# A change to a kernel

A Trainium2 kernel in raw Bass. Each change is traced through the code before it is run; then its result is given, and at the end why.

## The inputs

From the reference program:

~~~python
D_MODEL = 1024
BATCH = 1
SEQ = 256
DEPTH = 2
GRID_W = 64
CTX_LEN = 256
N_EVEN = (DEPTH + 1) // 2
N_ODD = DEPTH // 2
MLA_HEADS = 8
QK_NOPE_DIM = 64
QK_ROPE_DIM = 32
QK_HEAD_DIM = QK_NOPE_DIM + QK_ROPE_DIM
V_HEAD_DIM = 64
Q_LORA_RANK = 384
KV_LORA_RANK = 256
QK_SCALE = QK_HEAD_DIM ** -0.5
ROPE_BASE = 10000.0
BLOCK_Q = 128
CONV_GROUPS = 8
CONV_GROUP_DIM = 64
CONV_DIM = CONV_GROUPS * CONV_GROUP_DIM
CONV_WIDTH = 3
CONV_OFFSET = Q_LORA_RANK + KV_LORA_RANK + QK_ROPE_DIM
IN_PROJ_DIM = CONV_OFFSET + 3 * CONV_DIM
MIX_OUT_DIM = MLA_HEADS * V_HEAD_DIM + CONV_DIM
FOURIER_GROUPS = 4
FOURIER_GROUP_DIM = D_MODEL // FOURIER_GROUPS
D_FF = ((8 * D_MODEL + 3 * 256 - 1) // (3 * 256)) * 256
EPS = 1e-6
POOL_WINDOWS = (2, 4, 8, 16)
POOL_GROUP = 64
POOL_WIDTH = POOL_GROUP * len(POOL_WINDOWS)
ATTN_HEADS = 4
ATTN_HEAD_DIM = 64
ATTN_WIDTH = ATTN_HEADS * ATTN_HEAD_DIM
IDX_HEADS = 8
IDX_DIM = 64
TOPK_MAX = 256
Q_BLOCK = 128
HGRN_HEADS = 4
HGRN_EXPAND = 128
def setup_inputs(seed=0):
    out = dict(first_inputs(seed))
    for name, value in second_inputs(seed + 1).items():
        if name != "x":
            out[name + "_2"] = value
    return out
def setup_inputs(seed=0):
    import zlib
    import numpy as np
    out = dict(_drawn_inputs(seed))
    spreads = {}
    factors = {'ctx': 3.344,
     'norm2_g': 3.248,
     'q_norm_g': 8.0,
     'kv_norm_g': 8.0,
     'q_gain': 8.0,
     'k_gain': 8.0,
     'b_ada_2': 4.918,
     'pool_scale_2': 8.0,
     'hgrn_lb_2': 8.0,
     'hgrn_norm_g_2': 28.252,
     'rel_bias_2': 2.987}
    for name, (base, spread) in spreads.items():
        noise = np.random.default_rng([zlib.crc32(name.encode()), seed]).standard_normal(out[name].shape)
        drawn = base * np.exp(spread * noise) if base else spread * noise
        out[name] = __import__('jax').numpy.asarray(drawn.astype(out[name].dtype))
    for name, factor in factors.items():
        out[name] = (out[name] * factor).astype(out[name].dtype)
    return out
~~~

## The kernel

This version passes the check below. Parts that the changes do not touch are left out, as marked.

~~~python
from contextlib import ExitStack
import numpy as np
import concourse.bass as bass
from concourse import mybir
ALU = mybir.AluOpType
ACT = mybir.ActivationFunctionType
F32 = mybir.dt.float32
AX = mybir.AxisListType.X
P = 128
T = 256
D = 1024
KD = D // P
TT = T // P
FF = 2816
KF = FF // P
DEPTH = 2
MLA_H, NOPE, ROPE, VD = 8, 64, 32, 64
QKD = NOPE + ROPE
QL, KVL = 384, 256
KQ, KKV = QL // P, KVL // P
CONV = 512
KC = CONV // P
QK_SCALE = QKD ** -0.5
AH, IH = 4, 8
TOPK = 64
BUCKETS, MAX_DIST = 32, 128
HH = 4
KEY_MAX = float(np.float32(1.0 - 1e-6))
ALPHA = (2 * DEPTH) ** 0.25
IDX_SCALE = (64 ** -0.5) * (IH ** -0.5)
AT_SCALE = 64 ** -0.5
TAKEN, UNSEEN = -3.3e38, -3.0e38
SUBS = ["mla", "ffn", "fourier", "ffn", "ffn", "mix", "ffn", "ffn", "mix", "ffn"]
FIRST2 = 4
MODC = 3 * D
ADA_C = 128
ADA_N = MODC // ADA_C
FIRST_N = 12
FIRST_SLOTS = 6
SLOTS = 3
SLOT = 4096
NBANK = 3
HF, HQ, QI, KI, AQ, AK, HG = 0, 4, 8, 12, 13, 15, 17
NPROJ = 21
LEVELS = [64, 32, 16, 8, 4]
HEAD_ORDER = [0, 2, 1, 3]
GATES_AT = [3, 1, 1, 1, 1, 1, 1, 1, 1]
VC, NVEC = {}, 0
for _name, _n in (("norm_g", 32), ("q_norm", 3), ("kv_norm", 2), ("q_gain", 2), ("conv", 12), ("ln_g", 48),
                  ("ln_b", 48), ("pool_scale", 4), ("lb", 8), ("hgrn_norm", 8)):
    VC[_name] = NVEC
    NVEC += _n
SUM_IN = {0: 2, 1: 3, 3: 4, 4: 5, 5: 6, 6: 7, 7: 8, 8: 9}
FIRST_PHASE = {"mla": "in_a", "ffn": "w13", "fourier": "dft", "mix": "mproj"}
class Phase:
    def __init__(self, name, src, nb, cols, first, unit0, per):
        self.name, self.src, self.nb, self.cols, self.first = name, src, nb, cols, first
        self.unit0, self.per = unit0, per
def build(nc, I, out, stop=10, dbg=None):
    subs = SUBS[:stop]
    with ExitStack() as ctx:
        def sb(name, shape):
            return ctx.enter_context(nc.sbuf_tensor(name, shape, F32))
        def sem(name):
            return ctx.enter_context(nc.semaphore(name))
# ... lines 66 to 72 left out
        big = sb("big", [P, 24, T])
        proj = sb("proj", [P, 24, T])
        rec = sb("rec", [P, 16, T])
        tok = sb("tok", [P, TT, 1024])
        att = sb("att", [P, 8, T])
# ... lines 78 to 81 left out
        bias = sb("bias", [P, AH, TT, T])
        cols = sb("cols", [P, 3, KD])
        csil = sb("csil", [P, 3, KD])
        ada_b = sb("ada_b", [P, 10, 24])
        mod = sb("mod", [P, 24])
        modc = sb("modc", [P, 16])
        vec = sb("vec", [P, NVEC])
# ... lines 89 to 92 left out
        ident = sb("ident", [P, P])
        masks = sb("masks", [P, 6, P])
        causal = sb("causal", [P, TT, T])
        poolw = sb("poolw", [P, DEPTH, 2, 64])
        work = sb("work", [P, 2, T])
        top8 = sb("top8", [P, 16])
        lin = [ctx.enter_context(nc.psum_tensor(f"lin{i}", [P, 512], F32)) for i in range(NBANK)]
        pstat = ctx.enter_context(nc.psum_tensor("pstat", [P, 512], F32))
        pa = [ctx.enter_context(nc.psum_tensor(f"small_ps{i}", [P, 512], F32)) for i in range(4)]
        bias_rows = nc.dram_tensor("bias_rows", [AH, P * 512 + 512], F32, kind="Internal").ap()
# ... lines 103 to 108 left out
        s_first_products = sem("first_products")
# ... lines 110 to 171 left out
        s_rope_tables_used = sem("rope_tables_used")
        s_rotated = sem("rotated")
        s_row_exp = sem("row_exp")
        s_row_max = sem("row_max")
        s_rstd_made = sem("rstd_made")
        s_sigmoid_z = sem("sigmoid_z")
        s_silu = sem("silu")
        s_silu_c = sem("silu_c")
        s_silu_q_and_out_gate = sem("silu_q_and_out_gate")
        s_squares = sem("squares")
        s_sums_over_features = sem("sums_over_features")
        s_tables_dma = sem("tables_dma")
        s_weights_ready = sem("weights_ready")
        s_weights_turned = sem("weights_turned")
        s_weights_turned_taken = sem("weights_turned_taken")
        s_x_centred = sem("x_centred")
        s_x_dma = sem("x_dma")
        s_x_new = sem("x_new")
        s_x_scaled = sem("x_scaled")
        followed = {}
        def nth(eng, s, times=1):
            key = (str(eng.engine), s.num)
            followed[key] = followed.get(key, 0) + times * (16 if s.num in by_dma else 1)
            return followed[key]
        by_dma = {x.num for x in (s_bias_dma, s_bias_rows_dma, s_cols_dma, s_ctx_dma, s_result_dma, s_tables_dma, s_x_dma)}
        phases, takes, unit0, unit_end = [], [], {}, []
        count = {"a": 0, "d": 0}
        def phase(s, name, src, nb, width, units, taker):
            first = phases[-1].first + phases[-1].nb if phases else 0
            phases.append(Phase((s, name), src, nb, width, first, len(takes), units // nb))
            unit_end.extend(len(takes) + (b + 1) * (units // nb) for b in range(nb))
            unit0[s, name] = len(takes)
            for _ in range(units):
                count[taker] += 1
                takes.append((taker, count[taker]))
        nf = nm = 0
        for s, kind in enumerate(subs):
            if kind == "mla":
                phase(s, "in_a", I["w_in_a"], 1, 4096, 3, "a")
                phase(s, "in_b", I["w_in_b"], 1, 1280, 2, "a")
                phase(s, "in_c", I["w_in_c"], 3, 4096, 6, "a")
                phase(s, "uq", I["w_uq"], 1, KQ * MLA_H * QKD, 4, "a")
                phase(s, "ukv", I["w_ukv"], 1, 2048, 12, "a")
                phase(s, "wo", I["w_o"], 2, 4096, 8, "d")
# ... lines 216 to 222 left out
            else:
                phase(s, "mproj", I["mproj"][nm], 5, 4096, 10, "a")
                phase(s, "mlast", I["mlast"][nm], 1, 1088, 1, "a")
                phase(s, "mtok", I["mtok"][nm], 2, 4096, 4, "a")
                phase(s, "pool", I["poolm"], 1, 2048, 2, "a")
                phase(s, "gates", I["gates"][nm], 6, 4096, 12, "a")
                phase(s, "branch", I["branch"][nm], 2, 4096, 16, "d")
# ... lines 230 to 232 left out
        def blocks(eng, ph):
            whole = ph.nb // SLOTS if ph.nb >= 2 * SLOTS else 0
            if whole:
                with eng.Fori(0, whole) as i:
                    for j in range(SLOTS):
                        yield i, j
            for b in range(whole * SLOTS, ph.nb):
                yield b // SLOTS, b % SLOTS
        def taken(u):
            who, n = takes[u]
            return (s_taken_by_act if who == "a" else s_taken_by_dve), n
        def head_squares(n):
            return (xc, sq)[n % 8 // 4][0:QKD, 2 * (n % 4):2 * (n % 4) + 2]
        def first_slot(n):
            return n if n < FIRST_SLOTS else n % 3
        def first_weights(n):
            i = first_slot(n)
            w = (big, proj)[i // 3][:, 8 * (i % 3):8 * (i % 3) + 8].rearrange("p a b -> p (a b)")
            return w
        block = ctx.enter_context(nc.Block())
        @block.sync
        def _(sp):
            sp.dma_start(cols[:], I["cols"]).then_inc(s_cols_dma, 16)
            sp.dma_start(x[:], I["x"]).then_inc(s_x_dma, 16)
            sp.dma_start(rec[:, 8:16], I["ctx"]).then_inc(s_ctx_dma, 16)
            for dst, src in ((vec[:], I["vec"]), (ada_b[:], I["ada_b"]), (ident[:], I["ident"]),
                             (masks[:], I["masks"]), (causal[:], I["causal"]), (poolw[:], I["poolw"]),
                             (bias[0:QKD, 0], I["rope"]), (bias[0:QKD, 1, 0, 0:QKD], I["rot"]),
                             (sil[0:BUCKETS], I["onehot"]), (work[0:BUCKETS], I["relb"])):
                sp.dma_start(dst, src).then_inc(s_tables_dma, 16)
            def load_first(n):
                if n >= FIRST_SLOTS:
                    sp.wait_ge(s_first_products, n - (FIRST_SLOTS if n < 9 else 3) + 1)
                sp.dma_start(first_weights(n), I["ada_first"][n]).then_inc(s_ada_first_dma[first_slot(n)], 16)
            for n in range(9):
                load_first(n)
            def load(ph, i, j):
                n, slot = ph.first + j, (ph.first + j) % SLOTS
                if not isinstance(i, int):
                    sp.wait_ge(s_unit, i * SLOTS * ph.per + (ph.unit0 + (j + 1 - SLOTS) * ph.per))
                elif i * SLOTS + n >= SLOTS:
                    sp.wait_ge(s_unit, unit_end[i * SLOTS + n - SLOTS])
                sp.dma_start(ring[slot][:, 0:ph.cols], ph.src[i * SLOTS + j]).then_inc(s_weights[slot], 16)
            for ph in phases:
                whole = ph.nb // SLOTS if ph.nb >= 3 * SLOTS else 1
                for j in range(min(SLOTS, ph.nb)):
                    load(ph, 0, j)
                if whole > 1:
                    with sp.Fori(1, whole) as i:
                        for j in range(SLOTS):
                            load(ph, i, j)
                for b in range(whole * SLOTS, ph.nb):
                    load(ph, b // SLOTS, b % SLOTS)
                if ph.name == (0, "in_b"):
                    for n in range(9, FIRST_N):
                        load_first(n)
                if ph.name == (0, "wo"):
                    sp.wait_ge(s_rope_tables_used, nth(sp, s_rope_tables_used))
                    sp.wait_ge(s_bias_rows_dma, nth(sp, s_bias_rows_dma, AH))
                    for a in range(AH):
                        for tt in range(TT):
                            at = 255 - P * tt
                            src = bias_rows[a, at:at + P * 511].rearrange("(p s) -> p s", s=511)[:, 0:T]
                            sp.dma_start(bias[:, a, tt, :], src).then_inc(s_bias_dma, 16)
            if len(subs) > FIRST2:
                sp.wait_ge(s_x_new, nth(sp, s_x_new, KD * (len(subs) - FIRST2)))
            sp.wait_ge(*taken(len(takes) - 1))
            sp.dma_start(out, x[:]).then_inc(s_result_dma, 16)
            sp.wait_ge(s_result_dma, nth(sp, s_result_dma))
        @block.gpsimd
        def _(pool):
            def load(n):
                if n < ADA_N * (len(subs) - 1):
                    pool.dma_start(ada_ring[n % 2][:], I["ada"][n]).then_inc(s_ada_dma[n % 2], 16)
            load(0)
            load(1)
            pool.memset(ones[:], 1.0).then_inc(s_fills, 1)
            pool.memset(eps[:, 0:1], 1e-6).then_inc(s_fills, 1)
            pool.memset(eps[:, 1:2], 1e-5).then_inc(s_fills, 1)
            pool.wait_ge(s_silu_c, nth(pool, s_silu_c))
            def product(w, c, dst):
                cb = csil[:, c, :].unsqueeze(2).broadcast_to([P, KD, ADA_C])
                pool.tensor_tensor(w, w, cb, ALU.mult).then_inc(s_pool_chain, 1)
                pool.wait_ge(s_pool_chain, nth(pool, s_pool_chain))
                pool.tensor_tensor(w[:, 0:4], w[:, 0:4], w[:, 4:8], ALU.add).then_inc(s_pool_chain, 1)
                pool.wait_ge(s_pool_chain, nth(pool, s_pool_chain))
                pool.tensor_tensor(w[:, 0:2], w[:, 0:2], w[:, 2:4], ALU.add).then_inc(s_pool_chain, 1)
                pool.wait_ge(s_pool_chain, nth(pool, s_pool_chain))
                pool.tensor_tensor(dst, w[:, 0], w[:, 1], ALU.add).then_inc(s_pool_chain, 1)
                pool.wait_ge(s_pool_chain, nth(pool, s_pool_chain))
            for s in range(1, len(subs)):
                if s > 1:
                    pool.wait_ge(s_modulation_summed, nth(pool, s_modulation_summed))
                for b in range(ADA_N):
                    n = (s - 1) * ADA_N + b
                    pool.wait_ge(s_ada_dma[n % 2], (n // 2 + 1) * 16)
                    product(ada_ring[n % 2][:], 0 if s < FIRST2 else 2, ada_sum[:, b * ADA_C:(b + 1) * ADA_C])
                    load(n + 2)
                pool.sem_inc(s_ada_ready, 1)
        @block.scalar
        def _(act):
            A = nc.scalar.activation
            def take(u, pairs):
                act.wait_ge(s_unit, (u) + 1)
                for dst, lo, hi, p0, p1 in pairs:
                    src = lin[u % NBANK][p0:p1, lo:hi]
                    if len(dst.shape) == 3:
                        src = src.rearrange("p (a b) -> p a b", a=dst.shape[1])
                    ins = A(dst, src, ACT.Copy)
                ins.then_inc(s_taken_by_act, 1)
            act.wait_ge(s_cols_dma, nth(act, s_cols_dma))
# ... lines 344 to 347 left out
            def bias_rows_out():
                for a in range(AH):
                    act.wait_ge(s_bias_row_summed, nth(act, s_bias_row_summed))
                    rows = tok[:].rearrange("p a b -> p (a b)")[:, a * 512:(a + 1) * 512]
                    A(rows, pa[a][:], ACT.Copy).then_inc(s_bias_row_taken, 1)
                    act.wait_ge(s_bias_row_taken, nth(act, s_bias_row_taken))
                    act.dma_start(bias_rows[a, 0:P * 512].rearrange("(p s) -> p s", s=512), rows)\
                       .then_inc(s_bias_rows_dma, 16)
            def deviation(e=0):
                act.wait_ge(s_sums_over_features, nth(act, s_sums_over_features))
                A(sd[:], pstat[:, 0:T], ACT.Sqrt, scale=1.0 / D, bias=eps[:, e:e + 1]).then_inc(s_deviation, 1)
            def squares(dst, src, last_unit=None):
                for k in range(0, KD, 2):
                    if last_unit is not None:
                        act.wait_ge(*taken(last_unit - (KD - 1) + k + 1))
                    A(dst[:, k:k + 2], src[:, k:k + 2], ACT.Square).then_inc(s_squares, 1)
            def col(name, n=0):
                return vec[:, VC[name] + n:VC[name] + n + 1]
            def mix(s):
# ... lines 367 to 373 left out
                take(u + 15, [(work[:], 0, 512, 0, P)])
                A(rec[:, 0:4], proj[:, HF:HF + 4], ACT.Sigmoid, scale=-1.0).then_inc(s_sigmoid_z, 1)
                A(proj[:, HQ:HQ + 4], proj[:, HQ:HQ + 4], ACT.Silu).then_inc(s_act_chain, 1)
                act.wait_ge(s_act_chain, nth(act, s_act_chain))
                A(proj[:, HG:HG + 4], proj[:, HG:HG + 4], ACT.Silu).then_inc(s_silu_q_and_out_gate, 1)
                act.wait_ge(s_silu_q_and_out_gate, nth(act, s_silu_q_and_out_gate))
                act.wait_ge(s_key_capped, nth(act, s_key_capped))
                A(proj[:, HF:HF + 4], proj[:, HF:HF + 4], ACT.Ln, scale=-1.0, bias=1.0).then_inc(s_log_forget, 1)
                for n in range(TT * IH // 2):
                    act.wait_ge(s_index_products, nth(act, s_index_products))
# ... lines 384 to 393 left out
                def gate_units(n):
                    for _ in range(n):
                        m = g[0]
                        g[0] += 1
                        act.wait_ge(s_unit, (u + 17 + m) + 1)
                        A(big[:, 2 * m:2 * m + 2],
                          lin[(u + 17 + m) % NBANK][:].rearrange("p (a b) -> p a b", a=2),
                          ACT.Sigmoid).then_inc(s_taken_by_act, 1)
                def exp_level(n):
                    act.wait_ge(s_exponents, nth(act, s_exponents))
                    A(xc[:, 4:8], xc[:, 0:4], ACT.Exp).then_inc(s_level_exps, 1)
                    if n == 6:
                        A(xc[:, 0:4], xc[:, 0:4], ACT.Exp, scale=-1.0).then_inc(s_level_exps, 1)
# ... lines 407 to 440 left out
            for s, kind in enumerate(subs):
# ... lines 442 to 454 left out
                for k in range(KD):
                    shift, scale = mod[:, k:k + 1], mod[:, 8 + k:9 + k]
                    if s < FIRST2:
                        act.wait_ge(s_x_scaled, nth(act, s_x_scaled))
                        A(h[:, k], xc[:, k], ACT.Identity, bias=shift).then_inc(s_h_ready, 1)
                    else:
                        if s == FIRST2:
                            act.wait_ge(*taken(before - (KD - 1) + k))
                        else:
                            act.wait_ge(s_x_new, nth(act, s_x_new))
                        A(h[:, k], x[:, k], ACT.Identity, scale=scale, bias=shift).then_inc(s_h_ready, 1)
                if kind == "mla":
                    for k in range(KD):
# ... lines 468 to 485 left out
                    A(sq[:, 1:3], pa[0][:].rearrange("p (a b) -> p a b", a=2), ACT.Sqrt,
                      scale=1.0 / KVL, bias=eps[:, 0:1]).then_inc(s_latent_deviation, 1)
                    qh = big[0:QKD, 16:24]
                    kh = big[:, 0:16].rearrange("p (h t) c -> p h (t c)", t=2)
                    u = unit0[s, "uq"]
                    act.wait_ge(s_latents_normed, nth(act, s_latents_normed))
                    def head_deviation(n):
                        act.wait_ge(s_head_sum, nth(act, s_head_sum))
                        A(head_squares(n), pa[n % 4][0:QKD].rearrange("p (a b) -> p a b", a=2), ACT.Sqrt,
                          scale=1.0 / QKD, bias=eps[0:QKD, 0:1]).then_inc(s_head_deviation, 1)
                    for n in range(12):
                        if n < 4:
# ... lines 498 to 555 left out
        def _(dve):
            V = nc.vector
            def col(name, n=0):
                return vec[:, VC[name] + n:VC[name] + n + 1]
            def keep_modulation(s, sums):
                dve.wait_ge(s_modulation_summed, nth(dve, s_modulation_summed))
                V.tensor_tensor(ada_b[:, s], sums, ada_b[:, s], ALU.add).then_inc(s_modulation_kept, 1)
                dve.wait_ge(s_modulation_kept, nth(dve, s_modulation_kept))
            def modulation(s):
                if s:
                    V.tensor_copy(mod[:], ada_b[:, s]).then_inc(s_dve_chain, 1)
                else:
                    dve.wait_ge(s_first_summed, nth(dve, s_first_summed))
                    V.tensor_tensor(mod[:, 0:16], pa[3][:, 0:32:2], ada_b[:, 0, 0:16], ALU.add).then_inc(s_dve_chain, 1)
                dve.wait_ge(s_dve_chain, nth(dve, s_dve_chain))
                scale, gate = mod[:, 8:16], mod[:, 16:24]
                if s < FIRST2:
                    g = vec[:, VC["norm_g"] + 8 * s:VC["norm_g"] + 8 * s + 8]
                    if s == 0:
                        V.tensor_tensor(modc[:], pa[3][:, 1:32:2], ada_b[:, 0, 0:16], ALU.add).then_inc(s_dve_chain, 1)
                        dve.wait_ge(s_dve_chain, nth(dve, s_dve_chain))
                        V.scalar_tensor_tensor(modc[:, 8:16], modc[:, 8:16], 1.0, g, ALU.add, ALU.mult).then_inc(s_dve_chain, 1)
# ... lines 578 to 580 left out
                else:
# ... lines 582 to 584 left out
                    dve.wait_ge(s_modulation_ready, nth(dve, s_modulation_ready))
            def make_rstd(dst):
                dve.wait_ge(s_deviation, nth(dve, s_deviation))
                V.reciprocal(dst, sd[:]).then_inc(s_rstd_made, 1)
                dve.wait_ge(s_rstd_made, nth(dve, s_rstd_made))
            def residual(s, name):
# ... lines 591 to 605 left out
            def mla(s):
                dve.wait_ge(s_first_summed, nth(dve, s_first_summed))
                V.tensor_tensor(mod[:, 16:24], pa[3][:, 32:48:2], ada_b[:, 0, 16:24], ALU.add).then_inc(s_dve_chain, 1)
                dve.wait_ge(s_dve_chain, nth(dve, s_dve_chain))
                cq, ckv = proj[:, 12:15], proj[:, 15:19]
# ... lines 611 to 630 left out
                dve.wait_ge(s_dve_chain, nth(dve, s_dve_chain))
                V.tensor_tensor(zp[:, :, 1:T + 1], proj[:, 4:8], proj[:, 8:12], ALU.mult).then_inc(s_dve_chain, 1)
                dve.wait_ge(s_dve_chain, nth(dve, s_dve_chain))
                for k in range(KC):
# ... lines 635 to 637 left out
                for w in (1, 2):
# ... lines 639 to 642 left out
                    dve.wait_ge(s_dve_chain, nth(dve, s_dve_chain))
                V.tensor_tensor(h[:, 4:8], proj[:, 0:4], y, ALU.mult).then_inc(s_conv_done, 1)
                for n in range(12):
                    dve.wait_ge(s_head_deviation, nth(dve, s_head_deviation))
# ... lines 647 to 657 left out
                for n in range(8):
                    dve.wait_ge(s_half_turned, nth(dve, s_half_turned))
                    v = big[64:96, 16 + 2 * n:18 + 2 * n] if n < 4 else big[64:96, 4 * (n - 4):4 * (n - 4) + 3:2]
                    t = sq[64:96, 0:2]
                    ps = pa[n % 4][64:96].rearrange("p (a b) -> p a b", a=2)
# ... lines 663 to 673 left out
                        V.tensor_scalar(small[:, 16 + n % 2:17 + n % 2],
                                        small[:, 20 + n % 2:21 + n % 2], QK_SCALE, None, ALU.mult).then_inc(s_row_max, 1)
                    if n:
                        m = (n - 1) % 2
                        dve.wait_ge(s_row_exp, nth(dve, s_row_exp))
                        V.reciprocal(small[:, 22 + m:23 + m], small[:, 18 + m:19 + m]).then_inc(s_dve_chain, 1)
                        dve.wait_ge(s_dve_chain, nth(dve, s_dve_chain))
                        p = sq[:, 2 * m:2 * m + 2]
                        V.tensor_scalar(p, p, small[:, 22 + m:23 + m], None, ALU.mult).then_inc(s_p_normed, 1)
            def mix(s):
                l = subs[:s].count("mix")
                key, run, q_l, k_l = rec[:, 0:4], rec[:, 4:8], rec[:, 8:12], rec[:, 12:16]
                dve.wait_ge(s_sigmoid_z, nth(dve, s_sigmoid_z))
                for a in range(HH):
                    ins = V.tensor_scalar(key[:, a], key[:, a], lbv[:, 6 + l, a:a + 1], None, ALU.mult)
                ins.then_inc(s_dve_chain, 1)
                dve.wait_ge(s_dve_chain, nth(dve, s_dve_chain))
                V.tensor_scalar(proj[:, HF:HF + 4], key, KEY_MAX, None, ALU.min).then_inc(s_key_capped, 1)
                V.memset(rec[:, 8:16], 0.0).then_inc(s_dve_chain, 1)
                dve.wait_ge(s_dve_chain, nth(dve, s_dve_chain))
                dve.wait_ge(s_log_forget, nth(dve, s_log_forget))
                for a in range(HH):
                    ins = V.tensor_tensor_scan(run[:, a], ones[:, 0:1].broadcast_to([P, T]), proj[:, HF + a], 0.0,
                                               ALU.mult, ALU.add)
                ins.then_inc(s_dve_chain, 1)
                dve.wait_ge(s_dve_chain, nth(dve, s_dve_chain))
                for n in range(TT * IH // 2):
                    dve.wait_ge(s_index_relu, nth(dve, s_index_relu))
                    tt, acc = n // 4, sil[:, n // 4]
                    for c in range(2):
                        r = att[:, 2 * (n % 2) + c]
                        head = tt * IH + 4 * (n % 4 // 2) + 2 * c + n % 2
                        w = small[:, head:head + 1]
# ... lines 707 to 712 left out
                        else:
                            V.scalar_tensor_tensor(acc, r, w, acc, ALU.mult, ALU.add).then_inc(s_index_relu_used, 1)
                            dve.wait_ge(s_index_relu_used, nth(dve, s_index_relu_used))
                dve.wait_ge(s_unit, (unit0[s, "pool"] + 1) + 1)
                V.tensor_scalar(work[:], causal[:], -1.0, -UNSEEN, ALU.add, ALU.mult).then_inc(s_dve_chain, 1)
                dve.wait_ge(s_dve_chain, nth(dve, s_dve_chain))
                V.scalar_tensor_tensor(sil[:], sil[:], IDX_SCALE, causal[:], ALU.mult, ALU.mult).then_inc(s_dve_chain, 1)
                dve.wait_ge(s_dve_chain, nth(dve, s_dve_chain))
                V.tensor_tensor(sil[:], sil[:], work[:], ALU.add).then_inc(s_dve_chain, 1)
                dve.wait_ge(s_dve_chain, nth(dve, s_dve_chain))
                for r in range(TOPK // 8):
                    for tt in range(TT):
                        src = sil[:, tt] if r == 0 else work[:, tt]
                        V.max(top8[:, 8 * tt:8 * tt + 8], src).then_inc(s_dve_chain, 1)
                        dve.wait_ge(s_dve_chain, nth(dve, s_dve_chain))
                        V.match_replace(work[:, tt], top8[:, 8 * tt:8 * tt + 8], src, TAKEN).then_inc(s_dve_chain, 1)
                        dve.wait_ge(s_dve_chain, nth(dve, s_dve_chain))
                V.scalar_tensor_tensor(sil[:], work[:], TAKEN, causal[:], ALU.is_equal, ALU.mult).then_inc(s_dve_chain, 1)
                dve.wait_ge(s_dve_chain, nth(dve, s_dve_chain))
                V.tensor_scalar(sil[:], sil[:], -1.0, 1e30, ALU.add, ALU.mult).then_inc(s_dve_chain, 1)
# ... lines 733 to 735 left out
                def halves(v, m):
                    return v.rearrange("p a b -> p (a b)").rearrange("p (b r) -> p b r", r=2 * m)
                def exponents(n):
                    d = xc[:, 0:4]
                    if n < 6:
                        m = ([P] + LEVELS)[n]
                        a, e = halves(run, m), halves(d, m)
                        mid = a[:, :, m - 1:m].broadcast_to([P, a.shape[1], m])
                        V.tensor_tensor(e[:, :, 0:m], mid, a[:, :, 0:m], ALU.subtract)
                        V.tensor_tensor(e[:, :, m:2 * m], a[:, :, m:2 * m], mid, ALU.subtract).then_inc(s_exponents, 1)
                    else:
                        a, e = halves(run, 2), halves(d, 2)
                        mid = a[:, :, 1:2].broadcast_to([P, a.shape[1], 4])
                        V.tensor_tensor(e, a, mid, ALU.subtract).then_inc(s_exponents, 1)
# ... lines 750 to 804 left out
 lg, lg, small[:, 32:36].unsqueeze(2).broadcast_to([P, AH, T]), ALU.mult).then_inc(s_weights_ready, 1)
# ... lines 806 to 811 left out
                for a in range(HH):
                    ins = V.scalar_tensor_tensor(o[:, a], o[:, a], col("hgrn_norm", l * HH + a), proj[:, HG + a],
                                                 ALU.mult, ALU.mult)
                ins.then_inc(s_recurrence_ready, 1)
# ... lines 816 to 818 left out
                for m in range(KD):
                    dve.wait_ge(s_unit, (u + 2 * m) + 1)
                    if m == 0:
                        dve.wait_ge(*taken(u - 1))
                    t = att[:, 0:2]
                    gates = big[:, m:m + KD + 1:KD]
                    V.tensor_tensor(t, lin[(u + 2 * m) % NBANK][:].rearrange("p (a b) -> p a b", a=2),
                                    gates, ALU.mult).then_inc(s_taken_by_dve, 1)
                    dve.wait_ge(s_unit, (u + 2 * m + 1) + 1)
                    V.tensor_tensor(att[:, 2], lin[(u + 2 * m + 1) % NBANK][:, 0:T],
                                    big[:, 2 * KD + m], ALU.mult).then_inc(s_taken_by_dve, 1)
                    dve.wait_ge(*taken(u + 2 * m + 1))
                    V.tensor_tensor(att[:, 0], att[:, 0], att[:, 1], ALU.add).then_inc(s_dve_chain, 1)
                    dve.wait_ge(s_dve_chain, nth(dve, s_dve_chain))
                    ins = V.tensor_tensor(h[:, m], att[:, 0], att[:, 2], ALU.add)
                    ins.then_inc(s_branches_merged, 1)
                    dve.wait_ge(s_branches_merged, nth(dve, s_branches_merged))
            dve.wait_ge(s_tables_dma, nth(dve, s_tables_dma, 10))
            dve.wait_ge(s_x_dma, nth(dve, s_x_dma))
            lb = [vec[:, VC["lb"] + HH * l:VC["lb"] + HH * l + HH] for l in range(DEPTH)]
            V.tensor_tensor(lbv[:, 0], lb[0], lb[1], ALU.max).then_inc(s_dve_chain, 1)
            dve.wait_ge(s_dve_chain, nth(dve, s_dve_chain))
            V.tensor_tensor(lbv[:, 1], lb[0], lbv[:, 0], ALU.subtract).then_inc(s_dve_chain, 1)
            dve.wait_ge(s_dve_chain, nth(dve, s_dve_chain))
            V.tensor_tensor(lbv[:, 2], lb[1], lbv[:, 0], ALU.subtract).then_inc(s_dve_chain, 1)
            dve.wait_ge(s_dve_chain, nth(dve, s_dve_chain))
            V.tensor_copy(lbv[:, 3], lbv[:, 0]).then_inc(s_bound_logits, 1)
            dve.wait_ge(s_bound_exps, nth(dve, s_bound_exps))
            V.tensor_tensor(lbv[:, 3], lbv[:, 1], lbv[:, 2], ALU.add).then_inc(s_dve_chain, 1)
            dve.wait_ge(s_dve_chain, nth(dve, s_dve_chain))
# ... lines 849 to 921 left out
        def _(pe):
            mm = nc.tensor.matmul
            def slot_of(ph, i, j):
                n = ph.first + j
                pe.wait_ge(s_weights[n % SLOTS], (i + (n // SLOTS + 1)) * 16)
                return ring[n % SLOTS]
            def bank(u, i=0, per=0):
                if isinstance(i, int):
                    u, i = u + i * per, 0
                    if u >= NBANK:
                        pe.wait_ge(*taken(u - NBANK))
                    return lin[u % NBANK]
                s, n = taken(u - NBANK)
                pe.wait_ge(s, i * per + n)
                return lin[u % NBANK]
            def tile_sum(dst, w, at, nk, rhs, m=P, step=None):
                for k in range(nk):
                    lo = at + k * (step or m)
                    ins = mm(dst, w[:, lo:lo + m], rhs(k), start=k == 0, stop=k == nk - 1)
                return ins
            def over_features(src, nk, dst):
                for k in range(nk):
                    ins = mm(dst, ones[:], src(k), start=k == 0, stop=k == nk - 1)
                return ins
            def squares_summed():
                for k in range(KD):
                    if k % 2 == 0:
                        pe.wait_ge(s_squares, nth(pe, s_squares))
                    ins = mm(pstat[:, 0:T], ones[:], sq[:, k], start=k == 0, stop=k == KD - 1)
                ins.then_inc(s_sums_over_features, 1)
            tiles_of_h = [0]
            def h_tile(k):
                while tiles_of_h[0] <= s * KD + k:
                    pe.wait_ge(s_h_ready, nth(pe, s_h_ready))
                    tiles_of_h[0] += 1
                return h[:, k]
            def modulation_sums(dst):
                pe.wait_ge(s_ada_ready, nth(pe, s_ada_ready))
                for m in range(24):
                    ins = mm(dst[:, m:m + 1], ada_sum[:, m * P:m * P + P], ones[:, 0:1], start=True, stop=True)
                ins.then_inc(s_modulation_summed, 1)
            def other_modulation(s):
                if SUM_IN.get(s, len(subs)) < len(subs):
                    modulation_sums(pa[3])
            def first_modulation(lo, hi):
                for n in range(lo, hi):
                    uses = 1 + (n - 3) // 3 if n >= FIRST_SLOTS else 1
                    pe.wait_ge(s_ada_first_dma[first_slot(n)], 16 * uses)
                    for m in (2 * n, 2 * n + 1):
                        for k in range(KD):
                            at = (m % 2 * KD + k) * P
                            ins = mm(pa[3][:, 2 * m:2 * m + 2], first_weights(n)[:, at:at + P], csil[:, 0:2, k],
                                     start=k == 0, stop=k == KD - 1)
                    ins.then_inc(s_first_products, 1)
                pe.wait_ge(s_first_products, hi)
                pe.sem_inc(s_first_summed, 1)
            def project(s, name, rhs):
                ph = by_name[s, name]
                nk = ph.cols // (ph.per * P)
                for i, j in blocks(pe, ph):
                    w = slot_of(ph, i, j)
                    for c in range(ph.per):
                        b = bank(ph.unit0 + j * ph.per + c, i, SLOTS * ph.per)
                        tile_sum(b[:, 0:T], w, c * nk * P, nk, rhs).then_inc(s_unit, 1)
            def pairs(ph, i, j, units, rhs):
                w = slot_of(ph, i, j)
                for c in range(units):
                    b = bank(ph.unit0 + j * ph.per + c, i, SLOTS * ph.per)
                    for g in range(2):
                        ins = tile_sum(b[:, g * T:(g + 1) * T], w, (2 * c + g) * KD * P, KD, rhs)
                    ins.then_inc(s_unit, 1)
            def turn(dst, src):
                return nc.tensor.transpose(dst, src, ident[:])
            def mla(s):
                hc = rec[:, 0:8]
# ... lines 997 to 1002 left out
                tile_sum(bank(u + 1)[:, 0:T], w, 2 * KD * P, KD, lat).then_inc(s_unit, 1)
                pe.wait_ge(s_context_ready, nth(pe, s_context_ready))
                b = bank(u + 2)
                tile_sum(b[:, 0:T], w, 3 * KD * P, KD, lat)
                tile_sum(b[:, T:2 * T], w, 3 * KD * P, KD, con).then_inc(s_unit, 1)
                w = slot_of(by_name[s, "in_b"], 0, 0)
                b = bank(u + 3)
                tile_sum(b[:, 0:T], w, 0, KD, lat)
                tile_sum(b[:, T:2 * T], w, 0, KD, con).then_inc(s_unit, 1)
                b = bank(u + 4)
                tile_sum(b[64:96, 0:T], w, KD * P, KD, lat, ROPE)
                tile_sum(b[64:96, T:2 * T], w, KD * P, KD, con, ROPE).then_inc(s_unit, 1)
                first_modulation(8, FIRST_N)
                for j in range(3):
                    pairs(by_name[s, "in_c"], 0, j, 2, lat)
                pe.wait_ge(s_latent_squares, nth(pe, s_latent_squares))
                over_features(lambda k: sq[:, k], KQ, pstat[:, 0:T])
                kv_sq = sq[:, 3:7].rearrange("p (k t) c -> p k (t c)", t=2)
                over_features(lambda k: kv_sq[:, k], KKV, pa[0][:]).then_inc(s_latent_sums, 1)
                pe.wait_ge(s_latents_normed, nth(pe, s_latents_normed))
                cq, ckv = proj[:, 12:15], proj[:, 15:19].rearrange("p (k t) c -> p k (t c)", t=2)
                def head_sum(n):
                    pe.wait_ge(s_head_squares, nth(pe, s_head_squares))
                    if n >= 4:
                        pe.wait_ge(s_head_deviation, nth(pe, s_head_deviation))
                    mm(pa[n % 4][0:QKD], ones[0:QKD, 0:QKD], head_squares(n).rearrange("p a b -> p (a b)"),
                       start=True, stop=True).then_inc(s_head_sum, 1)
                w = slot_of(by_name[s, "uq"], 0, 0)
                for n in range(4):
                    b = bank(u + 11 + n)
                    for c in range(2):
                        ins = tile_sum(b[0:QKD, c * T:(c + 1) * T], w, (2 * n + c) * QKD, KQ, lambda k: cq[:, k], QKD,
                                       MLA_H * QKD)
                    ins.then_inc(s_unit, 1)
                    if n:
# ... lines 1038 to 1057 left out
                for n in range(8):
# ... lines 1059 to 1062 left out
                    dst = pa[n % 4][0:QKD] if n < 4 else pa[n % 4][0:QKD].rearrange("p (a b) -> p a b", a=2)
                    mm(dst, rot, src, start=True, stop=True).then_inc(s_half_turned, 1)
                pe.wait_ge(s_rotated, nth(pe, s_rotated, 4))
                if len(subs) > 1:
                    pe.wait_ge(s_modulation_kept, nth(pe, s_modulation_kept))
                def logits(n):
                    a, tt = n // 2, n % 2
                    q = big[0:QKD, 16 + a, tt * P:tt * P + P]
                    mm(pa[n % 2][:], q, kh[0:QKD, a], start=True, stop=True).then_inc(s_logits, 1)
                def attend(n):
                    a, tt = n // 2, n % 2
# ... lines 1074 to 1098 left out
            def fourier(s):
# ... lines 1100 to 1102 left out
                dft_t = w[:, 1024:2048].rearrange("p (k c n) -> p k c n", k=2, c=2)
                fa = big[:, 0:16].rearrange("p (u a) b -> p u (a b)", a=2)
                for g in range(4):
                    for tt in range(TT):
# ... lines 1107 to 1110 left out
                pe.wait_ge(*taken(u + 7))
                for g in range(4):
                    b = bank(u + 8 + g)
                    for j in range(2):
                        for n, (tt, c) in enumerate(((0, 0), (0, 1), (1, 0), (1, 1))):
                            ins = mm(b[:, j * T:(j + 1) * T], fa[:, 2 * g + tt, c * T + j * P:c * T + j * P + P],
                                     dft_t[:, tt, c], start=n == 0, stop=n == 3)
                    ins.then_inc(s_unit, 1)
                pe.wait_ge(*taken(u + 11))
            def mix(s):
                l = subs[:s].count("mix")
                rhs = h_tile
                u = unit0[s, "mproj"]
                for n in range(5):
                    pairs(by_name[s, "mproj"], n // SLOTS, n % SLOTS, 2, rhs)
                w = slot_of(by_name[s, "mlast"], 0, 0)
                b = bank(u + 10)
                tile_sum(b[:, 0:T], w, 0, KD, rhs)
                for tt in range(TT):
                    for k in range(KD):
                        ins = mm(b[:, T + tt * IH:T + (tt + 1) * IH], h[:, k, tt * P:tt * P + P],
                                 w[:, 1024 + k * IH:1024 + (k + 1) * IH], start=k == 0, stop=k == KD - 1)
                ins.then_inc(s_unit, 1)
                for n in range(4):
                    if n % 2 == 0:
# ... lines 1136 to 1141 left out
                    ins.then_inc(s_unit, 1)
                w = slot_of(by_name[s, "pool"], 0, 0)
                b = bank(u + 15)
                pe.wait_ge(*taken(u + 12))
# ... lines 1146 to 1171 left out
                def gate_units(n):
                    for _ in range(n):
                        m = g[0]
                        g[0] += 1
                        if m % 2 == 0:
                            gw[0] = slot_of(ph, m // 2 // SLOTS, m // 2 % SLOTS)
                        b = bank(ph.unit0 + m)
                        for c in range(2):
                            ins = tile_sum(b[:, c * T:(c + 1) * T], gw[0], (2 * (m % 2) + c) * KD * P, KD, rhs)
                        ins.then_inc(s_unit, 1)
# ... lines 1182 to 1232 left out
                for tt in range(TT):
                    for a in range(HH):
                        dst = pa[tt][:, a * P:(a + 1) * P]
                        near = sq[:, 2 * tt + a // 2, (a % 2) * P:(a % 2) * P + P]
                        ins = mm(dst, tok[:, tt, 512 + a * P:512 + (a + 1) * P], near, start=True, stop=tt == 0)
                        if tt:
                            far = sq[:, 4 + a // 2, (a % 2) * P:(a % 2) * P + P]
                            ins = mm(dst, tok[:, 0, 512 + a * P:512 + (a + 1) * P], far, start=False, stop=True)
                    ins.then_inc(s_recurrence_out, 1)
                pe.wait_ge(s_recurrence_squares, nth(pe, s_recurrence_squares))
# ... lines 1243 to 1249 left out
                ph = by_name[s, "branch"]
                for m in range(KD):
                    if m % 4 == 0:
                        w = slot_of(ph, 0, m // 4)
                    at = (m % 4) * KD * P
                    b = bank(ph.unit0 + 2 * m)
                    tile_sum(b[:, 0:T], w, at, 2, lambda k: yab[:, k])
                    tile_sum(b[:, T:2 * T], w, at + 2 * P, 2, lambda k: yab[:, 2 + k]).then_inc(s_unit, 1)
                    b = bank(ph.unit0 + 2 * m + 1)
                    tile_sum(b[:, 0:T], w, at + 4 * P, 4, lambda k: rec[:, k]).then_inc(s_unit, 1)
                pe.wait_ge(s_branches_merged, nth(pe, s_branches_merged, KD))
            def bias_rows_made():
                pe.wait_ge(s_tables_dma, nth(pe, s_tables_dma, 10))
                for a in range(AH):
                    rb = work[0:BUCKETS].rearrange("p a b -> p (a b)")[:, a * P:(a + 1) * P]
                    mm(pa[a][:], rb, sil[0:BUCKETS].rearrange("p a b -> p (a b)"),
                       start=True, stop=True).then_inc(s_bias_row_summed, 1)
                pe.wait_ge(s_bias_row_taken, nth(pe, s_bias_row_taken, AH))
            pe.wait_ge(s_fills, nth(pe, s_fills, 3))
            for s, kind in enumerate(subs):
                if s < FIRST2:
                    squares_summed()
                if kind == "mla":
                    squares_summed()
                if s == 0:
                    bias_rows_made()
                    pe.wait_ge(s_silu_c, nth(pe, s_silu_c))
                    first_modulation(0, 8)
                if kind == "mla":
                    mla(s)
# ... lines 1280 to 1303 left out
def tables():
# ... lines 1305 to 1308 left out
    rope = np.zeros((QKD, 2, T))
# ... lines 1310 to 1315 left out
    rot = np.zeros((QKD, QKD), f)
# ... lines 1317 to 1327 left out
    S, U = i[:, None], i[None, :]
# ... lines 1329 to 1345 left out
def feature_major(v):
    v = np.asarray(v)
    if v.ndim == 1:
        return v.reshape(-1, P).T
    return v.T.reshape(-1, P, v.shape[0]).transpose(1, 0, 2)
def blocks_of(w, per):
    k, n = w.shape
    return w.reshape(k // P, P, n // (P * per), per, P).transpose(2, 1, 3, 0, 4).reshape(n // (P * per), P, -1)
def rows_in(w):
    return w.reshape(-1, P, w.shape[1]).transpose(1, 0, 2).reshape(P, -1)
def gate_up(a, b):
    k, n = a.shape
    w = np.stack([a.reshape(k, n // P, P), b.reshape(k, n // P, P)], 2).reshape(k, 2 * n)
    return blocks_of(w, 4)
def layout(v):
    L = tables()
# ... lines 1362 to 1411 left out
def kernel(**inputs):
    import concourse.bacc as bacc
    from concourse.bass_utils import run_bass_kernel_spmd
    nc = bacc.Bacc("TRN2", target_bir_lowering=False, num_devices=1)
    laid = layout({k: np.asarray(a) for k, a in inputs.items()})
    I = {k: nc.dram_tensor(f"in_{k}", a.shape, mybir.dt.from_np(a.dtype), kind="ExternalInput").ap()
         for k, a in laid.items()}
    out = nc.dram_tensor("out", (P, KD, T), F32, kind="ExternalOutput").ap()
    build(nc, I, out)
    r = run_bass_kernel_spmd(nc, [{f"in_{k}": a for k, a in laid.items()}], core_ids=[0])
    y = r.results[0]["out"]
    return np.ascontiguousarray(y.transpose(1, 0, 2).reshape(D, T).T[None])
~~~

## The check

Each version is built for the chip and then run in the instruction-level simulator with its race detector on. The run must end, and the outputs must be finite and agree with the reference within bounds. A version can fail by a data race, a semaphore race, a deadlock, NaN or inf, wrong values, a read of memory that it has not written, or a refusal by the build. The simulator fills memory that was never written with NaN and refuses most reads of bytes that still belong to an earlier tile.

## Change 1, to the kernel above

~~~diff
--- before.py
+++ after.py
@@ -181,6 +181,7 @@
         s_squares = sem("squares")
         s_sums_over_features = sem("sums_over_features")
         s_tables_dma = sem("tables_dma")
+        s_mixer_tables_dma = sem("mixer_tables_dma")
         s_weights_ready = sem("weights_ready")
         s_weights_turned = sem("weights_turned")
         s_weights_turned_taken = sem("weights_turned_taken")
@@ -247,17 +248,14 @@
             return n if n < FIRST_SLOTS else n % 3
         def first_weights(n):
             i = first_slot(n)
-            w = (big, proj)[i // 3][:, 8 * (i % 3):8 * (i % 3) + 8].rearrange("p a b -> p (a b)")
-            return w
+            return (big, proj)[i // 3][:, 8 * (i % 3):8 * (i % 3) + 8].rearrange("p a b -> p (a b)")
         block = ctx.enter_context(nc.Block())
         @block.sync
         def _(sp):
             sp.dma_start(cols[:], I["cols"]).then_inc(s_cols_dma, 16)
             sp.dma_start(x[:], I["x"]).then_inc(s_x_dma, 16)
             sp.dma_start(rec[:, 8:16], I["ctx"]).then_inc(s_ctx_dma, 16)
-            for dst, src in ((vec[:], I["vec"]), (ada_b[:], I["ada_b"]), (ident[:], I["ident"]),
-                             (masks[:], I["masks"]), (causal[:], I["causal"]), (poolw[:], I["poolw"]),
-                             (bias[0:QKD, 0], I["rope"]), (bias[0:QKD, 1, 0, 0:QKD], I["rot"]),
+            for dst, src in ((vec[:], I["vec"]), (ada_b[:], I["ada_b"]), (ident[:], I["ident"]), (bias[0:QKD, 0], I["rope"]), (bias[0:QKD, 1, 0, 0:QKD], I["rot"]),
                              (sil[0:BUCKETS], I["onehot"]), (work[0:BUCKETS], I["relb"])):
                 sp.dma_start(dst, src).then_inc(s_tables_dma, 16)
             def load_first(n):
@@ -286,6 +284,8 @@
                 if ph.name == (0, "in_b"):
                     for n in range(9, FIRST_N):
                         load_first(n)
+                    for dst, src in ((masks[:], I["masks"]), (causal[:], I["causal"]), (poolw[:], I["poolw"])):
+                        sp.dma_start(dst, src).then_inc(s_mixer_tables_dma, 16)
                 if ph.name == (0, "wo"):
                     sp.wait_ge(s_rope_tables_used, nth(sp, s_rope_tables_used))
                     sp.wait_ge(s_bias_rows_dma, nth(sp, s_bias_rows_dma, AH))
@@ -304,12 +304,13 @@
             def load(n):
                 if n < ADA_N * (len(subs) - 1):
                     pool.dma_start(ada_ring[n % 2][:], I["ada"][n]).then_inc(s_ada_dma[n % 2], 16)
-            load(0)
-            load(1)
             pool.memset(ones[:], 1.0).then_inc(s_fills, 1)
             pool.memset(eps[:, 0:1], 1e-6).then_inc(s_fills, 1)
             pool.memset(eps[:, 1:2], 1e-5).then_inc(s_fills, 1)
             pool.wait_ge(s_silu_c, nth(pool, s_silu_c))
+            pool.wait_ge(s_first_products, 6)
+            load(0)
+            load(1)
             def product(w, c, dst):
                 cb = csil[:, c, :].unsqueeze(2).broadcast_to([P, KD, ADA_C])
                 pool.tensor_tensor(w, w, cb, ALU.mult).then_inc(s_pool_chain, 1)
@@ -683,6 +684,7 @@
             def mix(s):
                 l = subs[:s].count("mix")
                 key, run, q_l, k_l = rec[:, 0:4], rec[:, 4:8], rec[:, 8:12], rec[:, 12:16]
+                dve.wait_ge(s_mixer_tables_dma, 3 * 16)
                 dve.wait_ge(s_sigmoid_z, nth(dve, s_sigmoid_z))
                 for a in range(HH):
                     ins = V.tensor_scalar(key[:, a], key[:, a], lbv[:, 6 + l, a:a + 1], None, ALU.mult)
@@ -833,7 +835,7 @@
                     ins = V.tensor_tensor(h[:, m], att[:, 0], att[:, 2], ALU.add)
                     ins.then_inc(s_branches_merged, 1)
                     dve.wait_ge(s_branches_merged, nth(dve, s_branches_merged))
-            dve.wait_ge(s_tables_dma, nth(dve, s_tables_dma, 10))
+            dve.wait_ge(s_tables_dma, nth(dve, s_tables_dma, 7))
             dve.wait_ge(s_x_dma, nth(dve, s_x_dma))
             lb = [vec[:, VC["lb"] + HH * l:VC["lb"] + HH * l + HH] for l in range(DEPTH)]
             V.tensor_tensor(lbv[:, 0], lb[0], lb[1], ALU.max).then_inc(s_dve_chain, 1)
@@ -1012,9 +1014,9 @@
                 b = bank(u + 4)
                 tile_sum(b[64:96, 0:T], w, KD * P, KD, lat, ROPE)
                 tile_sum(b[64:96, T:2 * T], w, KD * P, KD, con, ROPE).then_inc(s_unit, 1)
-                first_modulation(8, FIRST_N)
                 for j in range(3):
                     pairs(by_name[s, "in_c"], 0, j, 2, lat)
+                first_modulation(8, FIRST_N)
                 pe.wait_ge(s_latent_squares, nth(pe, s_latent_squares))
                 over_features(lambda k: sq[:, k], KQ, pstat[:, 0:T])
                 kv_sq = sq[:, 3:7].rearrange("p (k t) c -> p k (t c)", t=2)
@@ -1120,6 +1122,7 @@
             def mix(s):
                 l = subs[:s].count("mix")
                 rhs = h_tile
+                pe.wait_ge(s_mixer_tables_dma, 3 * 16)
                 u = unit0[s, "mproj"]
                 for n in range(5):
                     pairs(by_name[s, "mproj"], n // SLOTS, n % SLOTS, 2, rhs)
@@ -1259,7 +1262,7 @@
                     tile_sum(b[:, 0:T], w, at + 4 * P, 4, lambda k: rec[:, k]).then_inc(s_unit, 1)
                 pe.wait_ge(s_branches_merged, nth(pe, s_branches_merged, KD))
             def bias_rows_made():
-                pe.wait_ge(s_tables_dma, nth(pe, s_tables_dma, 10))
+                pe.wait_ge(s_tables_dma, nth(pe, s_tables_dma, 7))
                 for a in range(AH):
                     rb = work[0:BUCKETS].rearrange("p a b -> p (a b)")[:, a * P:(a + 1) * P]
                     mm(pa[a][:], rb, sil[0:BUCKETS].rearrange("p a b -> p (a b)"),
~~~

### Trace

1. The diff, hunk by hunk.
 - A semaphore `s_mixer_tables_dma` is added. It is not put in `by_dma`.
 - `first_weights` returns its view directly. Its bytes in `big`/`proj` are the same.
 - The start-up list on sync goes from ten table DMAs to seven. `masks`, `causal` and `poolw` leave it.
 - Those three DMAs are issued after `load_first(9..11)`, under `(0, "in_b")`, on the new semaphore.
 - On gpsimd, `load(0)` and `load(1)` move behind the `s_silu_c` wait and a new `pool.wait_ge(s_first_products, 6)`.
 - `mix` on vector and `mix` on tensor each gain a wait for `3 * 16` on the new semaphore.
 - The two printed `s_tables_dma` waits go from ten to seven.
 - In tensor's `mla`, `first_modulation(8, FIRST_N)` moves from before the `in_c` loop to after it.

2. The new semaphore's arithmetic. `nth` multiplies by 16 only for members of `by_dma`, and the new name is absent from that set. Is a count wrong? Both waits use the literal `3 * 16`, and three DMAs each do `.then_inc(s_mixer_tables_dma, 16)`, so the total is 48. The Trainium skill's DMA page says that only the full count means all data landed, and 48 is the sum of all three. A second `mix` waits for 48 again and passes at once. The count closes.

3. The table waits. Seven DMAs remain: `vec`, `ada_b`, `ident`, rope, rot, onehot and relb. That makes 7 × 16 = 112, and `nth(dve, s_tables_dma, 7)` gives 112 on vector; on tensor `bias_rows_made` also gives 112. The consumers there are `work[0:BUCKETS]` and `sil[0:BUCKETS]`, both in the seven. Any further waiter on this semaphore would be in left-out lines, such as scalar's 344 to 347; nothing printed shows one.

4. Readers of the moved tables. The printed reads of `causal` are in vector's `mix`, after its new wait. No printed line reads `masks` or `poolw`; their readers fall in left-out lines. `ident`, which `turn` uses, stays in the start-up list.

5. The gpsimd wait. Who raises `s_first_products` to 6, and does that depend on gpsimd? In `first_modulation` the line `ins.then_inc(s_first_products, 1)` sits in the loop over `n`, once per block. Tensor reaches `first_modulation(0, 8)` after `pe.wait_ge(s_fills, ...)`, `squares_summed`, `bias_rows_made` and `s_silu_c`. The three fills are issued by gpsimd ahead of its new wait. For n = 0 to 5 the weights arrive without any wait on sync, because `n >= FIRST_SLOTS` is false. So the value 6 is reached without the ada loads, and gpsimd proceeds. The later ring waits, `(n // 2 + 1) * 16`, keep their numbering: `load(0)` and `load(1)` still precede `product` and `load(n + 2)`.

6. The value after the first call. `first_modulation(0, 8)` runs n = 0..7. For n = 6, sync waits for 6 − 6 + 1 = 1; for n = 7, for 2; for n = 8, for 3. All are met by tensor's products 0 to 2. Tensor's waits for the slots: n = 6 needs `uses` = 1 + 3 // 3 = 2, so 32 on slot 0, which the second load there gives. The call ends with `pe.wait_ge(s_first_products, hi)`, hi = 8. The semaphore then stands at exactly 8 and rises only at the next call, which begins at n = 8.

7. Sync's order. Phases are taken in turn: `in_a` (first = 0, one block), `in_b` (first = 1, one block), `in_c` (first = 2, three blocks). For the first two, `load` has i = 0 and j = 0, with `i * SLOTS + n` equal to 0 and 1, below `SLOTS`, so no wait. After `in_b`, `load_first` runs for 9, 10 and 11, with `sp.wait_ge(s_first_products, n - 3 + 1)`:
 - n = 9 waits for 7, which is met by 8.
 - n = 10 waits for 8, which is met.
 - n = 11 waits for 9, which needs the product of n = 8, because slot 11 % 3 = 2 still holds block 8.
Only after that third wait does sync issue the three mixer DMAs and enter the `in_c` phase.

8. Tensor's order after the change. In `mla` it handles `in_a` and `in_b`, ending with the two `ROPE` sums into `bank(u + 4)`. Then it runs
 `for j in range(3): pairs(by_name[s, "in_c"], 0, j, 2, lat)`
 and only then `first_modulation(8, FIRST_N)`. The first trip, j = 0, calls `slot_of`: n = 2 + 0 = 2, slot 2, wait `s_weights[2]` ≥ (0 + 0 + 1) × 16 = 16. Could anything else have raised `s_weights[2]`? `in_a` fills slot 0 and `in_b` fills slot 1, so slot 2 is first loaded by `in_c` block 0, n = 2. That load itself has no `s_unit` wait, since 2 < `SLOTS`, but it sits behind sync's wait in step 7.

9. Do the two waits close a cycle? Sync needs `s_first_products` ≥ 9, whose ninth increment is in `first_modulation(8, ...)`, behind tensor's wait for `s_weights[2]`. Tensor needs `s_weights[2]` ≥ 16, whose only issuer is sync, behind its wait for 9. Each sequencer stalls in its own instruction stream, and the Trainium skill's architecture page states that engines synchronise only through semaphores, so neither stream can skip ahead. In the version before, tensor's call for 8 to 11 came first: n = 8 was already loaded, gave 9, and released sync. The cycle is therefore new, and no timing avoids it.

10. The remaining places. The `mix` waits on vector and tensor would need the three mixer DMAs, which sync never issues; they lie behind the same stall. Gpsimd's loads may finish before it, and then gpsimd finishes its sub-layer 1 products and waits for `s_modulation_summed`, whose order is in left-out lines. These add no earlier failure.

11. Weighing. The cycle in step 9 is certain on every schedule: sync held at 9 with the count at 8, tensor held at 16 with slot 2 never loaded. No printed access before it lacks a writer or an order: the reduced table count and the delayed ada loads close in steps 3 and 5. The forecast is that the run stops early in the first sub-layer with sync and tensor waiting on each other.

Verdict before the run: it deadlocks (chance of passing: 2 in 100).

### Result

The version deadlocked.

~~~text
DeadlockException: Deadlock detected!
simulate(): machine quiescent with 14 timeline(s) still parked — deadlock:
  Core 0: PE waits for SP, SP waits for PE.
  The program has branches, so an instruction said to be still to come may never run.
  Core 0: PE is stuck at I-6561 (EventSemaphore, just before kernel.py:942): weights_in_slot2 (Sem102) is 0 and must be >= 16. SP I-85 (DMACopy, kernel.py:273) would add 16, but comes 4 instructions after I-81, where SP is stuck; 47 more instructi
~~~

## Trying a fix

Step 9 found this fault. PE's wait for `weights_in_slot2` (Sem102), 0 against 16, is tensor's j = 0 trip of `in_c`; SP I-85 is that block's load, four instructions behind I-81, which is likely `load_first(11)` waiting for nine products. The message is cut after "47 more instructi". A repair has to issue the `in_c` loads before sync waits for product 8. Moving sync's late group behind `in_c` matches tensor's new order and keeps it.

~~~diff
--- before.py
+++ after.py
@@ -282,5 +282,5 @@
                 for b in range(whole * SLOTS, ph.nb):
                     load(ph, b // SLOTS, b % SLOTS)
-                if ph.name == (0, "in_b"):
+                if ph.name == (0, "in_c"):
                     for n in range(9, FIRST_N):
                         load_first(n)
~~~

Sync now loads the three `in_c` blocks, waiting only for units of `in_a` and `in_b`. Tensor can finish `in_c` and multiply block 8, which raises the count to 9 and releases block 11. Slot reuse and the 48 of the mixer tables are unchanged. The remaining risk is a left-out wait: scalar may need a vector result behind the second `s_first_summed` before it takes `in_c` units, or a moved table may be read outside `mix`. Both seem less likely than a pass. Chance of passing: 85 in 100.

The patched version passed the check.

The pass confirms that sync's late group behind `in_c` cures the cycle; the patched version was not run on a chip. Blocks 9 to 11 and the mixer tables give up their place ahead of the `in_c` loads. "A repair has to issue the `in_c` loads" first is too strong: putting `first_modulation(8, FIRST_N)` back before the loop would also serve. The forecast's doubts about scalar and the tables guessed at left-out lines.

## Why change 1 failed

The deciding rule comes from the code: two in-order streams, each held at a count that only an instruction behind the other's wait can raise, never move again. Before the change, tensor's call for blocks 8 to 11 ahead of `in_c` kept that from happening. A chip would hang too: the Trainium skill's page on debugging hangs lists an unsatisfiable set of semaphore waits as a cause.

The trace in hindsight. Step 9 decided it and holds, joining step 7's wait for block 11 to step 8's wait on slot 2.

The first run does not settle steps 3 and 4, whose readers lie partly in left-out lines. The patched version keeps the reduced table counts and both `mix` waits, and its pass bears them out in the simulator, though it issues the mixer tables later still. Step 10's order after `s_modulation_summed` rests on left-out lines as well. No second fault showed in the run of the patched version.

To carry over. When a block of work moves later on one engine, list every semaphore count it raises and find which other queue waits for those counts before doing something, such as a load, that the work now placed ahead of it needs.
